# A change to a kernel

A Trainium2 kernel in raw Bass. Each change is traced through the code before it is run; then its result is given, and at the end why.

## The inputs

From the reference program:

~~~python
D_MODEL = 1024
BATCH = 1
SEQ = 512
DEPTH = 2
DEC_BATCH = 8
DEC_SEQ = 4
PAST_LEN = 2048
PAGE_SIZE = 128
N_A_LAYERS = DEPTH // 2
N_B_LAYERS = DEPTH - N_A_LAYERS
A_INNER = 2 * D_MODEL
A_HEADS = 4
A_HEAD_DIM = A_INNER // A_HEADS
A_QK_BLOCK = 4
CONV_W = 4
A_CHUNK = 64
A_PROJ_W = 4 * A_INNER + 2 * A_HEADS
B_HEADS = 16
B_KV_HEADS = 4
B_HEAD_DIM = D_MODEL // B_HEADS
B_GROUP = B_HEADS // B_KV_HEADS
B_WIDTH = B_HEADS * B_HEAD_DIM
N_BRANCH = 3
B_PROJ_W = 2 * B_WIDTH + N_BRANCH * B_HEADS
KV_PROJ_W = N_BRANCH * 2 * B_KV_HEADS * B_HEAD_DIM
ROPE_DIM = B_HEAD_DIM // 4
ROPE_THETA = 500000.0
CMP_LEN = 32
CMP_STRIDE = 16
CMP_HID = 2 * B_HEAD_DIM
SEL_BLOCK = 64
SEL_TOPN = 16
WINDOW = 512
Q_BLOCK = 128
FORCE_BONUS = 1e3
RMS_EPS = 1e-6
NEG = -1e30
kernel_name = "yoco_mlstm_nsa_decoder_step"
~~~

The reference program's inputs, by name, type and shape:

~~~text
x_prompt: float32 [1, 512, 1024]
x_sample: float32 [8, 4, 1024]
cache_kv_cmp: float32 [160, 128, 2, 4, 64]
cache_kv_sel: float32 [160, 128, 2, 4, 64]
cache_kv_win: float32 [8, 512, 2, 4, 64]
state_C: float32 [1, 8, 4, 512, 512]
state_n: float32 [1, 8, 4, 512]
state_m: float32 [1, 8, 4]
state_conv: float32 [1, 8, 3, 2048]
page_table: int32 [8, 16]
c_prompt: float32 [1, 1024]
c_sample: float32 [8, 1024]
a_norm_g: float32 [1, 1024]
a_ada_w: float32 [1, 1024, 3072]
a_ada_b: float32 [1, 3072]
a_w_in: float32 [1, 1024, 8200]
a_gate_b: float32 [1, 2, 4]
a_conv_w: float32 [1, 4, 2048]
a_conv_b: float32 [1, 2048]
a_wq: float32 [1, 512, 4, 4]
a_wk: float32 [1, 512, 4, 4]
a_hnorm_g: float32 [1, 4, 512]
a_skip: float32 [1, 2048]
a_w_out: float32 [1, 2048, 1024]
kv_norm_g: float32 [1024]
kv_ada_w: float32 [1024, 2048]
kv_ada_b: float32 [2048]
w_kv: float32 [1024, 1536]
kv_knorm_g: float32 [3, 64]
cmp_w1: float32 [2, 32, 64, 128]
cmp_b1: float32 [2, 128]
cmp_w2: float32 [2, 128, 64]
b_norm_g: float32 [1, 1024]
b_ada_w: float32 [1, 1024, 3072]
b_ada_b: float32 [1, 3072]
b_w_in: float32 [1, 1024, 2096]
b_qnorm_g: float32 [1, 64]
b_w_out: float32 [1, 1024, 1024]
~~~

## The kernel

This version passes the check below. Parts that the changes do not touch are left out, as marked.

~~~python
from contextlib import ExitStack
import concourse.bass as bass
import numpy as np
from concourse import mybir
from concourse.alu_op_type import AluOpType as ALU
F32 = mybir.dt.float32
I32 = mybir.dt.int32
ACT = mybir.ActivationFunctionType
AX = mybir.AxisListType
P = 128
D = 1024
KD = D // P
# ... lines 13 to 16 left out
TT = TP // P
AI, AH, AD = 2048, 4, 512
CW = 4
KH = AD // P
# ... lines 21 to 42 left out
def constants():
# ... lines 44 to 68 left out
    one9 = np.zeros((P, NS + 1)); one9[:, 0] = 1
# ... lines 70 to 94 left out
    both = np.arange(P)
# ... lines 96 to 109 left out
    at, cols = {}, 0
    order = [n for n in parts if n not in early] + list(early)
    for name in order:
        at[name] = (cols, parts[name][1])
        cols += parts[name][0].shape[1]
    return np.concatenate([parts[n][0] for n in order], 1), at, at[early[0]][0]
def allocator(nc, ctx, phase=""):
    def sb(name, shape, dt=F32):
        return ctx.enter_context(nc.sbuf_tensor(phase + name, list(shape), dt))
    def ps(name, shape):
        return ctx.enter_context(nc.psum_tensor(phase + name, list(shape), F32))
# ... lines 121 to 126 left out
    def sem(name):
        if not held:
            ctx.callback(give_back)
        held.append(nc.alloc_semaphore(phase + name))
        return held[-1]
    return sb, ps, sem
def hold(eng, sem, value, passed):
    eng.wait_ge(sem, value)
    eng.sem_inc(passed, 1)
def flat(ap, letters):
    return ap.rearrange(" ".join(letters) + " -> " + letters[0] + " (" + " ".join(letters[1:]) + ")")
def phase_inputs(nc, I, S):
    with ExitStack() as ctx:
        sb, ps, sem = allocator(nc, ctx, "start_")
# ... lines 141 to 158 left out
        bank = ps("bank", [P, 8, 512])
        (s_const, s_c, s_vec, s_x, s_conv, s_gw, s_n0, s_m0) = [sem(n) for n in (
            "const_in", "c_in", "vec_in", "x_in", "conv_in", "gate_in", "n0_in", "m0_in")]
        ada_in = [sem("ada_in0"), sem("ada_in1")]
        vec_t, vec_ok, c_tr, c_ok = sem("vec_transposed"), sem("vec_copied"), sem("c_transposed"), sem("c_copied")
        x_tr, x_ok = sem("x_transposed"), sem("x_copied")
        ada_mm, ada_cp, ada_tr, ada_ok = sem("ada_products"), sem("ada_copied"), sem("ada_transposed"), sem("ada_taken")
        pe_passed = sem("pe_passed")
        cv_tr, cv_ok = sem("conv_transposed"), sem("conv_copied")
        sq_ok, sum_ok, std_ok, rstd_ok = sem("squared"), sem("sums"), sem("std"), sem("rstd_ok")
        xn_ok, h_ok, hs_ok = sem("x_normed"), sem("h_prompt"), sem("h_sample")
        g_mm, g_li, g_abs, g_ln, g_rows, g_exp = [sem(n) for n in (
            "gate_products", "gate_raw", "gate_abs", "gate_log", "gate_rows", "gate_exp")]
        col_tr, col_ok, mb_mm, mb_ok, mb_exp = [sem(n) for n in (
            "columns_transposed", "columns_copied", "max_spread", "max_copied", "old_weights")]
        out_m, spill, next_in = sem("m_out"), sem("x_spilled"), sem("next_in")
        C = S.C
# ... lines 176 to 179 left out
        def _(sp):
# ... lines 181 to 197 left out
            for name, pairs in (("a_ada_w", 3), ("kv_ada_w", 2), ("b_ada_w", 3)):
                w = I[name] if len(I[name].shape) == 2 else I[name].rearrange("o k n -> (o k) n")
                w = w.rearrange("(k p) n -> p k n", p=P)
                with sp.Fori(0, pairs) as i:
                    for s in range(2):
                        sp.wait_ge(ada_mm, (i + done) * 2 + s + 1)
                        sp.dma_start(ada_w[:, s, :, :], w[:, :, bass.ds(i * 1024 + s * 512, 512)]).then_inc(
# ... lines 205 to 209 left out
            for s, region in ((0, 0), (1, 1)):
                sp.wait_ge(ada_mm, 2 + 15 + s)
                sp.dma_start(ada_w[:, s, :, :], w_next[:, :, region * AI:region * AI + AD]).then_inc(next_in, 16)
# ... lines 213 to 225 left out
        def _(pe):
            pe.sem_inc(ada_mm, 2)
# ... lines 228 to 313 left out
        def _(act):
# ... lines 315 to 321 left out
            act.dma_start(S.n0[1:, :], I["state_n"].rearrange("o n h d -> (o n) (h d)")).then_inc(s_n0, 16)
            act.sem_inc(ada_cp, 2)
# ... lines 324 to 358 left out
        def _(dve):
            dve.sem_inc(ada_ok, 2)
            dve.sem_inc(ada_tr, 2)
# ... lines 362 to 380 left out
            def ada(first, end, norms):
                with dve.Fori(first, end) as i:
                    for s in range(2):
                        dve.wait_ge(ada_tr, i * 2 + s + 3)
                        dve.tensor_tensor(S.ada[:, bass.ds(i * 8 + 4 * s, 4), :],
                                          bank[:, 4 + s, 0:36].rearrange("p (m n) -> p m n", m=4),
                                          bc(S.vec[:, bass.ds(i * 8 + 4 * s, 4)], 2, 9), ALU.add).then_inc(ada_ok, 1)
# ... lines 388 to 397 left out
            dve.tensor_tensor(hs, hs, bc(S.ada[:, 0:8, 1:], 3, TS_), ALU.add).then_inc(hs_ok, 1)
            ada(3, 5, ((1, 32, 72),))
            dve.wait_ge(g_mm, 1)
            for g, b, r in ((0, 2, LI), (1, 6, LF)):
                dve.tensor_scalar(rows[:, r, 0:TP], bank[0:AH, b, :], gate_b[:, g:g + 1], None, ALU.add)
                last = dve.tensor_scalar(rows[:, r, TP:T], bank[0:AH, 3, SS * (g + 1):SS * (g + 2)], gate_b[:, g:g + 1], None,
                                         ALU.add)
# ... lines 405 to 408 left out
            dve.tensor_tensor_scan(rows[:, B, :], C("keep"), rows[:, LF, :], 0.0, ALU.mult, ALU.add)
# ... lines 410 to 418 left out
            dve.tensor_tensor_scan(m_ext[:, 0:T], C("cut"), rows[:, V, :], -BIG, ALU.add, ALU.max)
            dve.tensor_copy(m_ext[:, T:], m0[:, 1:])
            dve.drain()
            dve.tensor_tensor(rows[:, LN, :], m_ext[:, 0:T], rows[:, B, :], ALU.add)
# ... lines 423 to 435 left out
            dve.tensor_copy(S.w_old9[:, :], bank[0:9, 7, 64:64 + AH])
# ... lines 437 to 447 left out
def phase_mlstm(nc, I, S):
    with ExitStack() as ctx:
        sb, ps, sem = allocator(nc, ctx, "mlstm_")
# ... lines 451 to 457 left out
        v = sb("v", [P, TT, AD]); vs = sb("vs", [P, AD])
        og = sb("og", [P, TT, AD]); ogs = sb("ogs", [SS, AD])
        kw = sb("kw", [P, TT, AD]); kwd = sb("kwd", [P, P])
# ... lines 461 to 463 left out
        cring = sb("cring", [P, 3, KH, AD])
        cg = sb("cg", [P, KH, 27])
        cur = sb("cur", [P, 3, 5]); curv = sb("curv", [P, 7, KH]); cur_old = sb("cur_old", [P, NS])
        den = sb("den", [P, 5]); ssum = sb("ssum", [P, 5]); junk = sb("junk", [P, AD])
        xs_e = sb("xs_e", [SS, SS]); st_s = sb("st_s", [SS, SS])
        bank = ps("bank", [P, 8, 512])
# ... lines 470 to 473 left out
        strips = flat(kt[:, :, :], "pkt")[:, 0:AD]
        o_strips = flat(acc[:, :, :], "pkx")[:, 0:AD]
        names = """sts_ok xc_mm xc_ok hist_ok acc_ok xconv_ok v_mm v_ok conv_tr convst_ok cg_ok
            z_mm z_ok o_mm o_ok bd_ok q_mm q_ok qks_mm qs_ok k_mm k_ok kw_mm kw_ok s_mm st_ok
            ss_mm decay_arg decay_ok den_mm num_mm num_ok cp_mm cp_ok n_mm n_ok kwn_ok outer_mm c_new nums_mm strips_ok vs_mm vs_ok os_mm os_ok
            total_mm hx_ok sum_ok hn_ok hns_ok hn_tr hn_used hns_tr hns_used act_ok""".split()
        E = {n: sem(n) for n in names}
        w_in = [sem("w_in0"), sem("w_in1")]
        c_in = [sem(f"c_in{i}") for i in range(3)]
        c_out, c_free, conv_free, act_free = [sem(n) for n in ("c_out", "c_free", "conv_free", "act_free")]
        outs, conv_out, act_out, next_in, rep_in = [sem(n) for n in ("small_out", "conv_out", "act_out", "next_in", "rep_in")]
        pool_passed, pe_passed = sem("pool_passed"), sem("pe_passed")
        convst = sb("convst", [27, AD])
        C = S.C
        PAIR = 2 * KH
        RING = NS + 1
        LOADS = [[n for n in range(NS) if n % 3 == s] for s in range(3)]
        big = ([(E["xc_ok"], 4, i) for i in range(4)] + [(E["v_ok"], 5, i) for i in range(4)]
# ... lines 492 to 506 stand in the diff
        w_dram = I["a_w_in"][0].rearrange("(k p) n -> p k n", p=P)
        c_dram = I["state_C"].rearrange("o n h (k p) e -> p (o n h) k e", p=P)
        cs_dram = I["o_Cs"].rearrange("o n h (k p) e -> p (o n h) k e", p=P)
        cp_dram = I["o_Cp"].rearrange("o n h (k p) e -> p (o n h) k e", p=P)
        @block.sync
        def _(sp):
# ... lines 513 to 515 left out
            for slot in w_in:
                sp.sem_inc(slot, 16)
            def load(h, slot, region, busy, count):
                sp.wait_ge(busy, count)
                sp.dma_start(win[:, slot, :, :], w_dram[:, :, bass.ds(h * AD + region * AI, AD)]).then_inc(w_in[slot], 16)
            def of_head(h):
                load(h, 0, 3, E["xc_mm"], h * 4 + 4)
                load(h, 1, 2, E["v_mm"], h * 5 + 5)
                for n in range(NS):
                    sp.wait_ge(c_free, h * RING + n + 1)
                    sp.dma_start(cring[:, n % 3, :, :], c_dram[:, bass.ds(h + n * AH, 1), :, :].rearrange(
                        "p a k e -> p (a k) e")).then_inc(c_in[n % 3], 16)
            with sp.Fori(0, AH - 1) as h:
                of_head(h)
                load(h + 1, 0, 0, E["z_mm"], h * PAIR + PAIR)
                load(h + 1, 1, 1, E["o_mm"], h * 5 + 5)
            of_head(AH - 1)
            wo = I["a_w_out"][0].rearrange("(k p) n -> p k n", p=P)
            for slot, (busy, n) in enumerate(((E["z_mm"], PAIR), (E["o_mm"], 5))):
                sp.wait_ge(busy, AH * n)
                sp.dma_start(S.stage[:, slot * KD * 512:(slot + 1) * KD * 512].rearrange("p (k n) -> p k n", k=16),
                             wo[:, :, slot * 256:(slot + 1) * 256]).then_inc(next_in, 16)
            sp.wait_ge(next_in, 32)
            sp.wait_ge(rep_in, 16 * (KH - 1))
            sp.wait_ge(E["n_ok"], AH + 1)
            sp.dma_start(I["o_np"].rearrange("o n h d -> (o n) (h d)"), S.n0[0:1, :]).then_inc(outs, 16)
            sp.dma_start(I["o_ns"].rearrange("o n h d -> (o n) (h d)"), S.n0[1:, :]).then_inc(outs, 16)
            sp.wait_ge(outs, 32)
        @block.gpsimd
        def _(pool):
            pool.sem_inc(c_free, 3)
            pool.sem_inc(conv_free, 1)
            pool.sem_inc(act_free, 1)
            with pool.Fori(0, AH) as h:
                hold(pool, E["sts_ok"], h + 1, pool_passed)
                hist = xpad[:, :, XW:].rearrange("p k (n x) -> p k n x", n=NS)
                c0 = S.conv0[:, bass.ds(h * (KH * 24), KH * 24)].rearrange("p (k n j) -> p k n j", k=KH, n=NS)
# ... lines 553 to 560 left out
                pool.dma_start(I["o_convp"][0, 0, :, bass.ds(h * AD, AD)], convst[0:3, :]).then_inc(conv_out, 16)
                pool.dma_start(I["o_convs"].rearrange("o n j c -> (o n j) c")[:, bass.ds(h * AD, AD)],
# ... lines 563 to 565 left out
                for n in range(NS):
                    if n > 1:
                        hold(pool, E["outer_mm"], h * 32 + 4 * (n - 1), pool_passed)
                    pool.tensor_scalar(kwn[:, n % 2, :], kwd[:, :], C("seq_of")[:, n:n + 1], None, ALU.mult).then_inc(
# ... lines 570 to 572 left out
                    if n > 0:
                        hold(pool, E["c_new"], h * 32 + 4 * n, pool_passed)
                        pool.dma_start(cs_dram[:, bass.ds(h + (n - 1) * AH, 1), :, :].rearrange("p a k e -> p (a k) e"),
# ... lines 576 to 578 left out
                pool.dma_start(cs_dram[:, bass.ds(h + (NS - 1) * AH, 1), :, :].rearrange("p a k e -> p (a k) e"),
                               cring[:, (NS - 1) % 3, :, :]).then_inc(c_out, 16)
                hold(pool, c_out, h * (16 * RING) + 16 * NS, c_free)
                hold(pool, E["cp_ok"], h * 4 + 4, pool_passed)
                pool.dma_start(cp_dram[:, bass.ds(h, 1), :, :].rearrange("p a k e -> p (a k) e"),
                               cring[:, NS % 3, :, :]).then_inc(c_out, 16)
                hold(pool, E["act_ok"], h + 1, pool_passed)
                pool.dma_start(S.act_scratch[:, bass.ds(h * KH, KH), :], szt[:, :, :]).then_inc(act_out, 16)
                hold(pool, c_out, h * (16 * RING) + 16 * RING, c_free)
                hold(pool, act_out, h * 16 + 16, act_free)
        @block.tensor
        def _(pe):
# ... lines 591 to 602 stand in the diff
                    if p >= 2:
# ... lines 604 to 610 stand in the diff
                    for o, at in ((take_big("xc", i), 0), (take_small("xc", i), HALF)):
                        for k in range(KD):
                            last = pe.matmul(o[:, 0:HALF], win[:, 0, k, i * P:(i + 1) * P], S.h[:, k, at:at + HALF],
                                             start=(k == 0), stop=(k == KD - 1))
# ... lines 615 to 621 left out
                pe.wait_ge(w_in[1], h * 32 + 16)
                sample_strips(take_small("vs"), 1, E["vs_mm"])
# ... lines 624 to 629 left out
                pe.matmul(take_small("vfold"), C("fold4"), strips, start=True, stop=True).then_inc(E["v_mm"], 1)
                pe.wait_ge(E["cg_ok"], h + 1)
                o = take_small("conv")
# ... lines 633 to 637 left out
                o_s = take_small("qks")
# ... lines 639 to 643 left out
                for j, (kind, mm) in enumerate((("q", E["q_mm"]), ("k", E["k_mm"]))):
                    for i in range(KH):
                        o = take_big(kind, i)
                        pe.matmul(o, bd[:, j, i, :], xconv[:, i, 0:TP], start=True, stop=True).then_inc(mm, 1)
                o = take_small("kwd")
# ... lines 649 to 651 left out
                for a in range(TT):
                    o = take_big("kw", a)
# ... lines 654 to 657 left out
                def gate_z(j):
                    i, half = j // 2, j % 2
                    o = take_small("z", j)
# ... lines 661 to 664 left out
                def gate_o(i):
                    o = take_small("o", i)
# ... lines 667 to 673 left out
                def state(n):
                    pe.wait_ge(c_in[n % 3], h * 16 * len(LOADS[n % 3]) + 16 * (LOADS[n % 3].index(n) + 1))
                    if n == 0:
                        pe.wait_ge(E["qs_ok"], h + 1)
                    for k in range(KH):
                        last = pe.matmul(bank[k * SS:(k + 1) * SS, 6, :], qn[:, k, n * SS:(n + 1) * SS], cring[:, n % 3, k, :],
                                         start=(n == 0), stop=(n == NS - 1), skip_group_check=True)
                    last.then_inc(E["nums_mm"], 1)
                    pe.wait_ge(E["kwn_ok"], h * 8 + n + 1)
                    if n == 0:
                        pe.wait_ge(E["v_ok"], h * 5 + 5)
                    for k in range(KH):
                        o = take_big("outer", n * KH + k)
                        pe.matmul(o, kwn[k * SS:(k + 1) * SS, n % 2, :], vs[k * SS:(k + 1) * SS, :], start=True,
                                  stop=True).then_inc(E["outer_mm"], 1)
                pe.wait_ge(w_in[0], h * 32 + 32)
                for j in range(PAIR):
                    gate_z(j)
                    if j % 2 == 1:
                        state(j // 2)
                pe.wait_ge(w_in[1], h * 32 + 32)
                sample_strips(take_small("os"), 1, E["os_mm"])
                for i in range(TT):
                    gate_o(i)
                    state(TT + i)
# ... lines 699 to 701 left out
                o = take_small("ss")
# ... lines 703 to 711 left out
                hold(pe, E["sts_ok"], h + 2, pe_passed)
# ... lines 713 to 726 left out
                for a in range(TT):
                    o = take_big("num", a)
                    for s in range(a + 1):
                        w = st[:, XE[s] + (a - s) * P:XE[s] + (a - s + 1) * P]
# ... lines 731 to 748 stand in the diff
                    for a in range(TT):
                        last = pe.transpose(o[:, a * P:(a + 1) * P], og[:, a, i * P:(i + 1) * P], ident)
                    last.then_inc(E["hn_tr"], 1)
                o = take_small("hns")
                hold(pe, E["hns_ok"], h + 1, pe_passed)
# ... lines 754 to 759 stand in the diff
                act.wait_ge(E["sts_ok"], h + 1)
                for i in range(KH):
                    act.wait_ge(E["xc_mm"], h * 4 + i + 1)
                    second = bank[:, b_small("xc", i), 0:HALF]
                    act.copy(xpad[:, i, CW - 1:CW - 1 + HALF], bank[:, b_big("xc", i), 0:HALF])
# ... lines 765 to 769 left out
                act.copy(strips, bank[:, b_small("vs"), :]).then_inc(E["vs_ok"], 1)
# ... lines 771 to 779 left out
                act.copy(convst[:, :], bank[0:27, b_small("conv"), :]).then_inc(E["convst_ok"], 1)
# ... lines 781 to 783 left out
                for i in range(KH):
                    act.wait_ge(E["k_mm"], h * 4 + i + 1)
                    act.mul(kt[:, i, 0:TP], bank[:, b_big("k", i), :], AD ** -0.5).then_inc(E["k_ok"], 1)
# ... lines 787 to 790 left out
                for j in range(PAIR):
                    act.wait_ge(E["z_mm"], h * PAIR + j + 1)
                    at = j % 2 * HALF
                    act.activation(szt[:, j // 2, at:at + HALF], bank[:, b_small("z", j), 0:HALF], ACT.Silu).then_inc(E["z_ok"], 1)
                act.wait_ge(E["os_mm"], h + 1)
                act.copy(o_strips, bank[:, b_small("os"), :]).then_inc(E["os_ok"], 1)
                for i in range(TT + 1):
                    act.wait_ge(E["o_mm"], h * 5 + i + 1)
                    o = bank[:, b_small("o", i), :]
                    if i < TT:
                        act.activation(og[:, i, :], o, ACT.Sigmoid).then_inc(E["o_ok"], 1)
                    else:
                        act.activation(ogs[:, :], o[0:SS, :], ACT.Sigmoid).then_inc(E["o_ok"], 1)
# ... lines 804 to 808 left out
                act.activation(ssum[0:SS, TT:TT + 1], ssum[0:SS, TT:TT + 1], ACT.Sqrt, scale=1.0 / AD,
# ... lines 810 to 814 left out
                act.activation(ssum[:, 0:TT], ssum[:, 0:TT], ACT.Sqrt, scale=1.0 / AD, bias=C("eps")[:, 0:1]).then_inc(
                    E["sum_ok"], 1)
                act.wait_ge(c_free, h * RING + RING)
                for i in range(KH):
                    act.wait_ge(E["cp_mm"], h * 4 + i + 1)
                    act.copy(cring[:, NS % 3, i, :], bank[:, b_big("cp", i), :]).then_inc(E["cp_ok"], 1)
        @block.vector
        def _(dve):
            dve.memset(qn[:, :, :], 0.0)
            dve.drain()
            dve.sem_inc(E["sts_ok"], 1)
            dve.sem_inc(E["n_ok"], 1)
            dve.sem_inc(E["hns_used"], 1)
            dve.sem_inc(E["hn_used"], 4)
            with dve.Fori(0, AH) as h:
                dve.tensor_copy(cur[:, :, 0:TT], S.cols[:, bass.ds(h, 1), :, 0:TT].rearrange("p o j a -> p (o j) a"))
                dve.tensor_copy(cur[0:SS, :, TT:TT + 1], S.cols[0:SS, bass.ds(h, 1), :, TT:TT + 1].rearrange(
                    "p o j a -> p (o j) a"))
                dve.tensor_copy(cur_old[:, :], S.w_old[:, bass.ds(h, 1), :].rearrange("p o n -> p (o n)"))
                dve.tensor_copy(curv[:, :, :], S.vec[:, 88:200].rearrange("p (r k) -> p r k", k=16)[:, :, bass.ds(h * KH, KH)])
                for j in range(2):
                    dve.tensor_tensor(bd[:, j].rearrange("p k (g c) -> p k g c", c=4),
                                      bc(S.wq[:, j, bass.ds(h * KH, KH), :], 2, 32),
# ... lines 838 to 842 left out
                for j in range(CW):
                    for i in range(KH):
                        if j == 0:
                            dve.tensor_scalar(acc[:, i, 0:w], xpad[:, i, 0:w], curv[:, 0, i:i + 1], None, ALU.mult)
                        else:
                            dve.scalar_tensor_tensor(acc[:, i, 0:w], xpad[:, i, j:j + w], curv[:, j, i:i + 1],
                                                     acc[:, i, 0:w], ALU.mult, ALU.add)
# ... lines 850 to 855 left out
                dve.tensor_copy(vs[:, :], bank[:, b_small("vfold"), :]).then_inc(E["v_ok"], 1)
                dve.wait_ge(E["cg_ok"], h + 1)
                for s in range(TT):
                    dve.tensor_scalar(xe[:, XE[s]:XE[s] + TP - s * P], S.mb[:, bass.ds(h, 1), s * P:TP].rearrange("p o t -> p (o t)"),
                                      cur[:, 0, s:s + 1], 0.0, ALU.subtract, ALU.max)
                dve.tensor_scalar(xs_e[:, :], S.mb[0:SS, bass.ds(h, 1), TP:T].rearrange("p o t -> p (o t)"), cur[0:SS, 0, TT:TT + 1], 0.0,
# ... lines 862 to 864 left out
                o = bank[:, b_small("qks"), 0:KH * SS].rearrange("p (k s) -> p k s", k=KH)
                dve.tensor_copy(qt[:, :, TP:T], o)
                dve.tensor_scalar(kt[:, :, TP:T], bank[:, b_small("qks"), KH * SS:2 * KH * SS].rearrange("p (k s) -> p k s", k=KH),
                                  AD ** -0.5, None, ALU.mult)
                o4 = o.rearrange("p k (n t) -> p k n t", n=NS)
                qd = qn[:, :, :].rearrange("p k (n x) -> p k n x", n=NS)[:, :, :, 0:TS_]
                for k in range(KH):
                    dve.tensor_tensor(qd[:, k], o4[:, k], S.w_inter[:, bass.ds(h, 1), :].rearrange(
# ... lines 873 to 875 left out
                n0h = S.n0t[:, bass.ds(h * (KH * 9), KH * 9)].rearrange("p (k n) -> p k n", k=KH)[:, :, 1:9]
# ... lines 877 to 880 left out
                dve.tensor_copy(cur[:, 1, TT:TT + 1], S.cols[:, bass.ds(h, 1), 1, TT:TT + 1].rearrange("p o a -> p (o a)"))
                dve.drain()
                dve.wait_ge(E["kw_mm"], h * 5 + 1)
                dve.tensor_scalar(kwd[:, :], bank[:, b_small("kwd"), 0:P], AD ** -0.5, cur[:, 1, TT:TT + 1], ALU.mult,
                                  ALU.mult).then_inc(E["kw_ok"], 1)
                for i in range(TT):
                    dve.wait_ge(E["kw_mm"], h * 5 + i + 2)
                    dve.tensor_scalar(kw[:, i, :], bank[:, b_big("kw", i), :], AD ** -0.5, cur[:, 1, i:i + 1], ALU.mult,
# ... lines 889 to 894 left out
                for n in range(NS):
                    for k in range(KH):
                        dve.wait_ge(E["outer_mm"], h * 32 + n * KH + k + 1)
                        c = cring[:, n % 3, k, :]
                        dve.scalar_tensor_tensor(c, c, cur_old[:, n:n + 1], bank[:, b_big("outer", n * KH + k), :],
                                                 ALU.mult, ALU.add).then_inc(E["c_new"], 1)
                dve.wait_ge(E["ss_mm"], h + 1)
                dve.tensor_tensor(st_s[:, :], bank[0:SS, b_small("ss"), 0:SS], xs_e[:, :], ALU.mult)
# ... lines 903 to 907 left out
                dve.drain().then_inc(E["sts_ok"], 1)
# ... lines 909 to 927 left out
                for a in range(TT):
                    dve.wait_ge(E["num_mm"], h * 4 + a + 1)
                    dve.scalar_tensor_tensor(og[:, a, :], bank[:, b_big("num", a), :], den[:, a:a + 1], og[:, a, :],
# ... lines 931 to 937 left out
                    dve.tensor_scalar(xconv[:, i, :], xconv[:, i, :], curv[:, 6, i:i + 1], None, ALU.mult)
                dve.wait_ge(E["sum_ok"], h * 2 + 2)
                dve.reciprocal(ssum[:, 0:TT], ssum[:, 0:TT])
                dve.drain()
# ... lines 942 to 953 stand in the diff
                                             xconv[:, i, 0:TP], ALU.mult, ALU.add).then_inc(E["hn_used"], 1)
                dve.wait_ge(E["hns_tr"], h + 1)
                for i in range(KH):
                    last = dve.scalar_tensor_tensor(xconv[:, i, TP:T], bank[:, b_small("hns"), i * SS:(i + 1) * SS],
                                                    curv[:, 5, i:i + 1], xconv[:, i, TP:T], ALU.mult, ALU.add)
# ... lines 959 to 964 stand in the diff
    dve.tensor_tensor(t, x, x, ALU.mult)
    dve.drain()
    s = ss[0:rows, 0:tiles * heads]
    dve.tensor_reduce(s, t.rearrange("p a h d -> p (a h) d"), AX.X, ALU.add)
# ... lines 969 to 987 left out
    dve.tensor_tensor(x2, parts[2], parts[3], ALU.add)
    dve.drain()
def phase_project(nc, I, S):
    with ExitStack() as ctx:
        sb, ps, sem = allocator(nc, ctx, "proj_")
# ... lines 993 to 995 left out
        at = KD * T + (TT + 1) * BW
# ... lines 997 to 1002 left out
        ss = sb("ss", [P, 5 * 8])
        rstd = sb("rstd", [P, T])
        norm_g = sb("norm_g", [P, 4, BD])
        strips = sb("strips", [P, 512])
# ... lines 1007 to 1016 stand in the diff
                 + [(E["q_ok"], b * 5 + a + 1) for b in range(2) for a in range(TT)] + [(E["z_ok"], i + 1) for i in range(8)]
                 + [(E["g_ok"], i + 1) for i in range(5)])
        n_before = {"kv": 0, "q": 12, "z": 20, "g": 28}
        trs = ([("k", br, pr) for br in (1, 2) for pr in range(2)] + [("ks",)] + [("q", hp) for hp in range(8)] + [("qs",)])
        block = ctx.enter_context(nc.Block())
        def bank_of(kind, i):
            return bank[:, (n_before[kind] + i) % 4, :]
        @block.sync
        def _(sp):
            wo = I["a_w_out"][0].rearrange("(k p) n -> p k n", p=P)
            slot_k16 = [wring[:, s, :].rearrange("p (k n) -> p k n", k=16) for s in range(2)]
# ... lines 1028 to 1030 left out
            sp.dma_start(S.x1[:, :, :], S.x_scratch).then_inc(E["x_in"], 16)
            for slot in w_in:
                sp.sem_inc(slot, 16)
            sp.dma_start(flat(norm_g[:, 0:3, :], "pad"), I["kv_knorm_g"].rearrange("a d -> (a d)").partition_broadcast(P)).then_inc(
                E["small_in"], 16)
# ... lines 1036 to 1044 stand in the diff
                    ("q", 1): (E["q_mm"], 10)}
            for c, (kind, b) in enumerate(chunks):
                if c < 2:
                    sp.wait_ge(E["wo_mm"], 4 + 2 * (c + 1))
                else:
                    sp.wait_ge(*done[chunks[c - 2]])
                if kind != "z":
                    src = (w_kv if kind == "kv" else w_b)[:, :, b * 512:(b + 1) * 512]
                    sp.dma_start(slot_k8[c % 2], src).then_inc(w_in[c % 2], 16)
                else:
                    for g in range(G):
                        for h in range(2):
                            src = w_b[:, :, bass.ds(BW + b * 512 + (h * G + g) * BD, BD)]
                            sp.dma_start(slot_k8[c % 2][:, :, bass.ds((g * 2 + h) * BD, BD)], src).then_inc(w_in[c % 2], 16)
            sp.dma_start(I["o_win_s"][:, 0:WIN - TS_].rearrange("n r c h d -> n (r c h d)"),
                         I["cache_kv_win"][:, TS_:].rearrange("n r c h d -> n (r c h d)")).then_inc(E["win_copy"], 16)
# ... lines 1061 to 1089 left out
            sp.wait_ge(E["win_copy"], 16)
            sp.wait_ge(E["rows_in"], 16 * 2 * BKV)
        @block.gpsimd
        def _(pool):
            pool.memset(S.kv[:, TT, :, :], 0.0).then_inc(E["zero_ok"], 1)
# ... lines 1095 to 1097 left out
            pool.memset(qn[:, TT, :], 0.0).then_inc(E["zero_ok"], 1)
        @block.tensor
        def _(pe):
            ident = C("ident")
            for s in range(2):
                pe.wait_ge(w_in[s], 16)
            for k in range(16):
                if k % KH == 0:
                    pe.wait_ge(act_parts[k // KH], 16)
                for b in range(4):
                    w = wring[:, b // 2, k * 256 + b % 2 * P:k * 256 + (b % 2 + 1) * P]
                    for o, at in ((bank[:, b, :], 0), (bank[:, 4 + b, :], HALF)):
# ... lines 1110 to 1122 stand in the diff
            pe.wait_ge(E["x_new"], 8)
            for k in range(KD):
                pe.wait_ge(E["sq_ok"], k + 1)
                for half in range(2):
                    last = pe.matmul(bank[:, 4 + half, 0:HALF], C("ones"), xn[:, k, half * HALF:(half + 1) * HALF],
                                     start=(k == 0), stop=(k == KD - 1))
            last.then_inc(E["sums"], 1)
            def take(kind, i):
                p = n_before[kind] + i
                if p >= 4:
# ... lines 1133 to 1139 stand in the diff
                    pe.wait_ge(E["h_bs_ok"], 1)
                h = h_kv if kind == "kv" else h_b
                if kind != "z":
                    mm = E["kv_mm"] if kind == "kv" else E["q_mm"]
                    for a in range(TT):
                        o = take(kind, b * TT + a)
# ... lines 1146 to 1150 left out
                        if a == 1:
                            if c == 0:
                                pe.wait_ge(E["h_kvs_ok"], 1)
                            else:
                                pe.wait_ge(E["strip_ok"], c)
# ... lines 1156 to 1159 left out
                            last.then_inc(E["strip_mm"], 1)
                    pe.wait_ge(E["strip_ok"], c + 1)
# ... lines 1162 to 1184 left out
            for j, it in enumerate(trs):
# ... lines 1186 to 1195 left out
                elif it[0] == "ks":
# ... lines 1197 to 1200 left out
                elif it[0] == "q":
# ... lines 1202 to 1208 left out
        def _(act):
# ... lines 1210 to 1227 left out
            def strip_out(c):
                act.wait_ge(E["strip_mm"], c + 1)
                if c > 0:
                    act.wait_ge(E["kv_mm"] if c <= 3 else E["q_mm"], 5 * c if c <= 3 else 5 * (c - 3))
                act.copy(strips[:, :], bank[:, 6, :]).then_inc(E["strip_ok"], 1)
            for c in range(3):
                strip_out(c)
            for n in range(2):
                act.wait_ge(E["k_sum"], n + 1)
                act.activation(ss[:, 0:20], ss[:, 0:20], ACT.Sqrt, scale=1.0 / BD, bias=C("eps")[:, 0:1]).then_inc(
                    E["k_root"], 1)
            act.wait_ge(E["zero_ok"], 2)
# ... lines 1240 to 1247 left out
            def q_root(n):
                act.wait_ge(E["q_sum"], n + 1)
                act.activation(ss[:, 0:40], ss[:, 0:40], ACT.Sqrt, scale=1.0 / BD, bias=C("eps")[:, 0:1]).then_inc(
# ... lines 1251 to 1275 left out
        def _(dve):
            dve.wait_ge(E["x_in"], 16)
            with dve.Fori(0, 2) as i:
                for b in range(4):
                    dve.wait_ge(E["wo_mm"], i * 4 + b + 1)
# ... lines 1281 to 1290 left out
                    dve.tensor_tensor(x, x, t, ALU.add).then_inc(E["x_new"], 1)
# ... lines 1292 to 1297 left out
            for j, (h, sh, ok) in enumerate(((h_kv, 24, E["h_kvs_ok"]), (h_b, 40, E["h_bs_ok"]))):
# ... lines 1299 to 1302 left out
                dve.tensor_tensor(hs, hs, bc(S.ada[:, sh:sh + 8, 1:], 3, TS_), ALU.add).then_inc(ok, 1)
            dve.wait_ge(E["zero_ok"], 1)
# ... lines 1305 to 1321 left out
def compress_pe(pe, E, it, M, piece, xt, hid, w1, w2, kcv, bank, ident, weights_in=0, between=None):
    for c in range(2):
# ... lines 1324 to 1340 left out
        if weights_in and c == 0:
            pe.wait_ge(E["w_in"], weights_in)
# ... lines 1343 to 1356 left out
def compress_act(act, E, it, M, xt, hid, b1, ss, bank, eps, between=None):
# ... lines 1358 to 1373 left out
    act.activation(ss[0:M - 1, 0:BKV], ss[0:M - 1, 0:BKV], ACT.Sqrt, scale=1.0 / BD, bias=eps[0:M - 1, 0:1]).then_inc(
        E["kc_root"], 1)
def compress_dve(dve, E, it, M, xt, kcv, ss, tmp, g, C, bank, between=None, last_piece=None):
# ... lines 1377 to 1400 left out
def load_blocks(pool, I, blk, name, out, loaded):
    src = I[name].rearrange("g (m p) c h d -> (g m) (p c h d)", p=CST)
    pool.indirect_dma_start(out, None, src, bass.IndirectOffsetOnAxis(ap=blk[:, 0:1], axis=0)).then_inc(loaded, 16)
def phase_prompt(nc, I, S):
    with ExitStack() as ctx:
        sb, ps, sem = allocator(nc, ctx, "prompt_")
# ... lines 1407 to 1417 left out
        ss = sb("ss", [P, 8])
# ... lines 1419 to 1426 left out
        bank = ps("bank", [P, 8, 512])
        names = (COMPRESS_SEMS + """ rows_in page_in w_in kct_tr kct_ok vcr_in vcr_zero sc_mm max_ok exp_ok p_ok tr pt_a pt_d
            pv_mm o_ok b1_in b1_tr c_arg c_exp c_ok coef_ok spill""").split()
        E = {n: sem(n) for n in names}
        C = S.C
# ... lines 1432 to 1449 left out
        def _(sp):
            sp.dma_start(b1r[:, :], I["cmp_b1"]).then_inc(E["b1_in"], 16)
            for c in range(2):
                sp.dma_start(S.w1[:, c], I["cmp_w1"][c].rearrange("(k q) d e -> (q d) k e", q=2)).then_inc(E["w_in"], 16)
                sp.dma_start(S.w2[:, c], I["cmp_w2"][c]).then_inc(E["w_in"], 16)
            sp.dma_start(S.kg0[:, :], I["kv_knorm_g"][0].partition_broadcast(P)).then_inc(E["w_in"], 16)
# ... lines 1456 to 1493 left out
        def _(pe):
# ... lines 1495 to 1543 left out
            def values(u):
# ... lines 1545 to 1547 left out
                if g == "c":
                    pe.sem_inc(E["pv_mm"], 1)
# ... lines 1550 to 1552 left out
                if first and m >= 2:
                    pe.wait_ge(E["o_ok"], m - 1)
# ... lines 1555 to 1577 left out
        def _(act):
# ... lines 1579 to 1607 left out
            for u in range(N + 4):
# ... lines 1609 to 1616 left out
                if u - 4 in last_of_pair:
                    pr, g = last_of_pair[u - 4]
                    act.wait_ge(E["pv_mm"], u - 3)
                    act.copy(S.ot[:, pr * G + g, 0:TP], bank[:, o_bank(pr, g), :]).then_inc(E["o_ok"], 1)
# ... lines 1621 to 1715 left out
def phase_sample(nc, I, S):
    with ExitStack() as ctx:
        sb, ps, sem = allocator(nc, ctx, "sample_")
        M = PAST // CST
        R = BH * TS_
# ... lines 1721 to 1735 left out
        at = 0
# ... lines 1737 to 1761 left out
        ss = sb("ss", [P, 8])
        bank = ps("bank", [P, 8, 512])
# ... lines 1764 to 1766 left out
        E = {n: sem(n) for n in names}
        C = S.C
# ... lines 1769 to 1774 left out
        last = Fills(BACK_KEYS + BACK_P, *last_at)
# ... lines 1776 to 1790 left out
        def _(sp):
            win_src = I["cache_kv_win"].rearrange("n (a p) c h d -> n p a (c h d)", p=P)
            sp.dma_start(winr[:, :, :], win_src[0:1].rearrange("o p a c -> p (o a) c")).then_inc(E["win_in"], 16)
            with sp.Fori(1, NS) as n:
                sp.wait_ge(E["pv_mm"], n)
                sp.dma_start(winr[:, :, :], win_src[bass.ds(n, 1)].rearrange("o p a c -> p (o a) c")).then_inc(E["win_in"], 16)
# ... lines 1797 to 2083 left out
        def _(dve):
# ... lines 2085 to 2097 left out
            def attend(seg, n, with_next):
# ... lines 2099 to 2115 left out
                dve.tensor_tensor(s[:, HW:HW + SS], bank[:, 10 % 3, HW + SS:HW + 2 * SS], hidden, ALU.add).then_inc(E["out_d"], 1)
# ... lines 2117 to 2132 left out
                dve.tensor_tensor(imp[:, :], bank[:, 4, 0:NSEL], C("forced"), ALU.add).then_inc(E["top_in"], 1)
# ... lines 2134 to 2190 left out
                dve.tensor_reduce(o_all[:, bass.ds(n, 1), :].rearrange("p o d -> p (o d)"),
                                  acc[:, :, :, :].rearrange("p b h d -> p d (b h)"), AX.X, ALU.add).then_inc(E["o2_ok"], 1)
# ... lines 2193 to 2203 left out
def phase_output(nc, I, S):
    with ExitStack() as ctx:
        sb, ps, sem = allocator(nc, ctx, "out_")
# ... lines 2207 to 2209 left out
        bank = ps("bank", [P, 8, 512])
        names = "x_in prod mm x_new tr y_ok outs".split()
        E = {n: sem(n) for n in names}
        C = S.C
# ... lines 2214 to 2283 left out
        S = Shared()
        S.const, S.n_late = sb("const", [P, n_late]), n_late
        def C(name):
            at, shape = const_at[name]
            w = int(np.prod(shape[1:]))
            table, at = (S.const, at) if at < n_late else (S.const1, at - n_late)
            ap = table[0:shape[0], at:at + w]
            if len(shape) == 3:
                ap = ap.rearrange("p (a b) -> p a b", a=shape[1])
            return ap
        S.C = C
        S.x_scratch = nc.dram_tensor("x_scratch", (P, KD, T), F32, kind="Internal").ap()
        S.act_scratch = nc.dram_tensor("act_scratch", (P, AI // P, T), F32, kind="Internal").ap()
        S.g_scratch = nc.dram_tensor("g_scratch", (SS, 3 * BH), F32, kind="Internal").ap()
        S.g_rows = nc.dram_tensor("g_rows", (P // 2, NS, 3), F32, kind="Internal").ap()
        S.stage = sb("stage", [P, 2 * KD * 512])
        S.blocks = sb("blocks", [P, NS], I32)
        S.blk = sb("blk", [P, 1], I32)
        S.vec = sb("vec", [P, 200])
        S.ada = sb("ada", [P, 64, NS + 1])
        S.gs = sb("gs", [P, 3, KD, NS + 1])
# ... lines 2305 to 2309 left out
            S.n0 = sb("n0", [NS + 1, AI]); S.n0t = sb("n0t", [P, 144])
            S.mb = sb("mb", [P, AH, T]); S.m0b = sb("m0b", [P, AH, NS])
            S.w_inter = sb("w_inter", [P, AH, SS]); S.w_old = sb("w_old", [P, AH, NS])
            S.w_old9 = sb("w_old9", [NS + 1, AH]); S.w_cur = sb("w_cur", [NS + 1, 1])
# ... lines 2314 to 2319 left out
        S.x1 = sb("x1", [P, KD, T])
        S.sz = sb("sz", [P, KD, T])
        S.qs = sb("qs", [P, 2, G, SS])
        S.kts = sb("kts", [P, 2, 2, SS])
        S.area = sb("area", [P, 3 * KD, T])
        area = flat(S.area[:, :, :], "pkt")
        S.ot = S.area[:, 0:KD, :]
        n_w1 = 2 * 16 * P
        S.w1 = area[:, KD * T:KD * T + n_w1].rearrange("p (c k e) -> p c k e", c=2, k=16)
        S.spare = area[:, KD * T + n_w1:]
        S.grow = sb("grow", [P, NS, 3])
        S.g_dup = [S.g_rows.rearrange("(h t) n b -> h t n b", t=TS_)[:, t] for t in range(TS_)]
        S.kvs = sb("kvs", [SS, 3 * 2 * BKV * BD])
        S.kg0 = sb("kg0", [P, BD])
        S.b1 = sb("b1", [P, 2]); S.w2 = sb("w2", [P, 2, BD])
# ... lines 2335 to 2348 left out
    arrays, I = {}, {}
# ... lines 2350 to 2352 left out
        I[name] = nc.dram_tensor(f"in_{name}", a.shape, mybir.dt.from_np(a.dtype), kind="ExternalInput").ap()
    table, at, n_late = constants()
# ... lines 2355 to 2357 left out
        I[name] = nc.dram_tensor(name, shape, F32, kind="ExternalOutput").ap()
# ... lines 2359 to 2361 left out
~~~

## The check

Each version is built for the chip and then run in the instruction-level simulator with its race detector on. The run must end, and the outputs must be finite and agree with the reference within bounds. A version can fail by a data race, a semaphore race, a deadlock, NaN or inf, wrong values, a read of memory that it has not written, or a refusal by the build. The simulator fills memory that was never written with NaN and refuses most reads of bytes that still belong to an earlier tile.

## Change 1, to the kernel above

~~~diff
--- before.py
+++ after.py
@@ -492,15 +492,16 @@
                + [(E["q_ok"], 4, i) for i in range(4)] + [(E["k_ok"], 4, i) for i in range(4)]
                + [(E["kw_ok"], 5, 1 + i) for i in range(4)] + [(E["c_new"], 32, i) for i in range(32)]
                + [(E["st_ok"], 4, i) for i in range(4)] + [(E["num_ok"], 4, i) for i in range(4)]
-               + [(E["cp_ok"], 4, i) for i in range(4)] + [(E["hn_used"], 4, i) for i in range(4)])
-        AT = {"xc": 0, "v": 4, "q": 8, "k": 12, "kw": 16, "outer": 20, "s": 52, "num": 56, "cp": 60, "hn": 64}
+               + [(E["cp_ok"], 4, 0), (E["cp_ok"], 4, 1)] + [(E["hn_used"], 4, 4 + i) for i in range(4)]
+               + [(E["cp_ok"], 4, 2), (E["cp_ok"], 4, 3)])
+        AT = {"xc": 0, "v": 4, "q": 8, "k": 12, "kw": 16, "outer": 20, "s": 52, "num": 56, "cp": 60, "hn": 62}
         small = ([(E["xc_ok"], 4, i) for i in range(4)] + [(E["vs_ok"], 1, 0), (E["v_ok"], 5, 4), (E["convst_ok"], 1, 0), (E["qs_ok"], 1, 0),
                  (E["kw_ok"], 5, 0)] + [(E["z_ok"], PAIR, i) for i in range(PAIR)] + [(E["os_ok"], 1, 0)]
-                 + [(E["o_ok"], 5, i) for i in range(5)] + [(E["sts_ok"], 1, 1), (E["n_ok"], 1, 1), (E["hns_used"], 1, 1)])
+                 + [(E["o_ok"], 5, i) for i in range(5)] + [(E["sts_ok"], 1, 1), (E["hns_used"], 1, 1), (E["n_ok"], 1, 1)])
         SMALL = {"xc": 0, "vs": 4, "vfold": 5, "conv": 6, "qks": 7, "kwd": 8, "z": 9, "os": 9 + PAIR, "o": 10 + PAIR,
-                 "ss": 15 + PAIR, "n": 16 + PAIR, "hns": 17 + PAIR}
+                 "ss": 15 + PAIR, "hns": 16 + PAIR, "n": 17 + PAIR}
         def b_big(kind, i=0):
-            return (AT[kind] + i) % 4
+            return (AT[kind] + i + (4 if kind == "cp" and i >= 2 else 0)) % 4
         def b_small(kind, i=0):
             return 4 + (SMALL[kind] + i) % 2
         block = ctx.enter_context(nc.Block())
@@ -591,12 +592,12 @@
             ident = C("ident")
             with pe.Fori(0, AH) as h:
                 def take_big(kind, i=0):
-                    p = AT[kind] + i
+                    p = AT[kind] + i + (4 if kind == "cp" and i >= 2 else 0)
                     if p >= 4:
                         s, n, at = big[p - 4]
                         pe.wait_ge(s, h * n + at + 1)
-                    else:
-                        pe.wait_ge(E["hn_used"], h * 4 + p + 1)
+                    elif p < 2:
+                        pe.wait_ge(E["hn_used"], h * 4 + p + 3)
                     return bank[:, p % 4, :]
                 def take_small(kind, i=0):
                     p = SMALL[kind] + i
@@ -604,7 +605,7 @@
                         s, n, at = small[p - 2]
                         pe.wait_ge(s, h * n + at + 1)
                     else:
-                        pe.wait_ge(E["n_ok"] if p == 0 else E["hns_used"], h + 1)
+                        pe.wait_ge(E["hns_used"] if p == 0 else E["n_ok"], h + 1)
                     return bank[:, 4 + p % 2, :]
                 pe.wait_ge(w_in[0], h * 32 + 16)
                 for i in range(KH):
@@ -731,18 +732,13 @@
                         last = pe.matmul(o, w, v[:, s, :], start=(s == 0), stop=(s == a))
                     last.then_inc(E["num_mm"], 1)
                 pe.wait_ge(E["kw_ok"], h * 5 + 5)
-                for i in range(KH):
+                def state(i):
                     o = take_big("cp", i)
                     for a in range(TT):
                         last = pe.matmul(o, kw[:, a, i * P:(i + 1) * P], v[:, a, :], start=(a == 0), stop=(a == TT - 1))
                     last.then_inc(E["cp_mm"], 1)
-                o = take_small("n")
-                for a in range(TT):
-                    pe.matmul(o[0:9, :], C("one9"), kw[:, a, :], start=(a == 0), stop=False)
-                for k in range(KH):
-                    last = pe.matmul(o[0:9, k * P:(k + 1) * P], C("seq_of9")[:, k, :], kwd[:, :], start=False,
-                                     stop=(k == KH - 1))
-                last.then_inc(E["n_mm"], 1)
+                state(0)
+                state(1)
                 pe.wait_ge(E["hn_ok"], h + 1)
                 for i in range(KH):
                     o = take_big("hn", i)
@@ -754,6 +750,16 @@
                 for i in range(KH):
                     last = pe.transpose(o[:, i * SS:(i + 1) * SS], ogs[:, i * P:(i + 1) * P], ident[0:SS, 0:SS])
                 last.then_inc(E["hns_tr"], 1)
+                state(2)
+                state(3)
+                o = take_small("n")
+                for a in range(TT):
+                    pe.matmul(o[0:9, :], C("one9"), kw[:, a, :], start=(a == 0), stop=False)
+                for k in range(KH):
+                    last = pe.matmul(o[0:9, k * P:(k + 1) * P], C("seq_of9")[:, k, :], kwd[:, :], start=False,
+                                     stop=(k == KH - 1))
+                last.then_inc(E["n_mm"], 1)
+                pe.wait_ge(E["cp_ok"], h * 4 + 4)
         @block.scalar
         def _(act):
             with act.Fori(0, AH) as h:
@@ -942,12 +948,6 @@
                 for a in range(TT):
                     dve.tensor_scalar(og[:, a, :], og[:, a, :], ssum[:, a:a + 1], None, ALU.mult)
                 dve.drain().then_inc(E["hn_ok"], 1)
-                dve.wait_ge(E["n_mm"], h + 1)
-                n_h = S.n0[:, bass.ds(h * AD, AD)]
-                dve.tensor_copy(S.w_cur[:, :], S.w_old9[:, bass.ds(h, 1)])
-                dve.drain()
-                dve.scalar_tensor_tensor(n_h, n_h, S.w_cur[:, 0:1], bank[0:9, b_small("n"), :], ALU.mult,
-                                         ALU.add).then_inc(E["n_ok"], 1)
                 for i in range(KH):
                     dve.wait_ge(E["hn_tr"], h * 4 + i + 1)
                     dve.scalar_tensor_tensor(xconv[:, i, 0:TP], bank[:, b_big("hn", i), :], curv[:, 5, i:i + 1],
@@ -959,6 +959,12 @@
                 last.then_inc(E["hns_used"], 1)
                 dve.drain()
                 dve.tensor_tensor(szt[:, :, :], xconv[:, :, :], szt[:, :, :], ALU.mult).then_inc(E["act_ok"], 1)
+                dve.wait_ge(E["n_mm"], h + 1)
+                n_h = S.n0[:, bass.ds(h * AD, AD)]
+                dve.tensor_copy(S.w_cur[:, :], S.w_old9[:, bass.ds(h, 1)])
+                dve.drain()
+                dve.scalar_tensor_tensor(n_h, n_h, S.w_cur[:, 0:1], bank[0:9, b_small("n"), :], ALU.mult,
+                                         ALU.add).then_inc(E["n_ok"], 1)
 def norm_rope(dve, x, heads, tmp, ss, g, cos, sin, summed, rooted, n):
     rows, tiles = x.shape[0], x.shape[1]
     t = tmp[0:rows, 0:tiles * heads * BD].rearrange("p (a h d) -> p a h d", a=tiles, h=heads)
@@ -1007,10 +1013,11 @@
         bank = ps("bank", [P, 8, 512])
         names = """x_in rows_in small_in wo_mm x_new sq_ok sums std_ok xn_ok h_kv_ok h_kvs_ok h_b_ok h_bs_ok kv_mm kv_ok q_mm
             q_ok z_mm z_ok g_mm g_ok k_sum k_root k_done q_sum q_root q_done tr tr_ok outs g_out g_back
-            win_copy zero_ok strip_mm strip_ok""".split()
+            win_copy zero_ok strip_mm strip_ok wo_head""".split()
         E = {n: sem(n) for n in names}
         w_in = [sem("w_in0"), sem("w_in1")]
         act_parts = [sem(f"act_in{i}") for i in range(4)]
+        wo_in = [sem(f"wo_in{i}") for i in range(4)]
         C = S.C
         chunks = [("kv", b) for b in range(3)] + [("q", b) for b in range(2)] + [("z", b) for b in range(2)]
         items = ([(E["kv_ok"], b * 5 + a + 1) for b in range(3) for a in range(TT)]
@@ -1036,9 +1043,11 @@
             sp.dma_start(norm_g[:, 3, :], I["b_qnorm_g"].rearrange("a d -> (a d)").partition_broadcast(P)).then_inc(
                 E["small_in"], 16)
             sp.dma_start(gw[:, :, :], I["b_w_in"][0, :, 2 * BW:].rearrange("(k p) g -> p k g", p=P)).then_inc(E["small_in"], 16)
-            for s in range(2):
-                sp.wait_ge(E["wo_mm"], 2 * (s + 1))
-                sp.dma_start(slot_k16[s], wo[:, :, 512 + s * 256:768 + s * 256]).then_inc(w_in[s], 16)
+            for k in range(4):
+                sp.wait_ge(*((E["wo_head"], k + 1) if k < 3 else (E["wo_mm"], 4)))
+                for s in range(2):
+                    sp.dma_start(slot_k16[s][:, k * KH:(k + 1) * KH, :],
+                                 wo[:, k * KH:(k + 1) * KH, 512 + s * 256:768 + s * 256]).then_inc(wo_in[k], 16)
             w_kv = I["w_kv"].rearrange("(k p) n -> p k n", p=P)
             w_b = I["b_w_in"][0].rearrange("(k p) n -> p k n", p=P)
             done = {("kv", 0): (E["kv_mm"], 5), ("kv", 1): (E["kv_mm"], 10), ("kv", 2): (E["kv_mm"], 15), ("q", 0): (E["q_mm"], 5),
@@ -1110,13 +1119,16 @@
                         last = pe.matmul(o[:, 0:HALF], w, act_in[:, k, at:at + HALF], start=(k == 0), stop=(k == 15))
                     if k == 15:
                         last.then_inc(E["wo_mm"], 1)
+                    elif k % KH == KH - 1 and b == 3:
+                        last.then_inc(E["wo_head"], 1)
             for s in range(2):
-                pe.wait_ge(w_in[s], 32)
                 for j in range(2):
                     b = 2 * s + j
                     pe.wait_ge(E["x_new"], b + 1)
                     for o, at in ((bank[:, b, :], 0), (bank[:, 4 + b, :], HALF)):
                         for k in range(16):
+                            if s == 0 and j == 0 and at == 0 and k % KH == 0:
+                                pe.wait_ge(wo_in[k // KH], 32)
                             w = wring[:, s, k * 256 + j * P:k * 256 + (j + 1) * P]
                             last = pe.matmul(o[:, 0:HALF], w, act_in[:, k, at:at + HALF], start=(k == 0), stop=(k == 15))
                     last.then_inc(E["wo_mm"], 1)
@@ -1133,7 +1145,7 @@
                     pe.wait_ge(*items[p - 4])
                 return bank_of(kind, i)
             for c, (kind, b) in enumerate(chunks):
-                pe.wait_ge(w_in[c % 2], 32 + 16 * (c // 2 + 1) + (112 if kind == "z" else 0))
+                pe.wait_ge(w_in[c % 2], 16 + 16 * (c // 2 + 1) + (112 if kind == "z" else 0))
                 w = wring[:, c % 2, :].rearrange("p (k n) -> p k n", k=KD)
                 if c == 3:
                     pe.wait_ge(E["h_b_ok"], 1)
~~~

### Trace

1. The hunks, in diff order.
- `big`/`AT`: release order becomes cp0, cp1, hn0..3, cp2, cp3; `AT["hn"]` is 62. `small`/`SMALL`: hns 24, n 25 (PAIR = 8). `b_big` adds 4 for cp2 and cp3.
- `take_big`: the same offset; the wrap wait exists only for p < 2, with `h * 4 + p + 3`.
- `take_small`: p 0 waits `hns_used`, p 1 waits `n_ok`.
- PE: `state` is redefined as a cp helper; cp2, cp3 and n move after the hns transposes; a final `cp_ok` wait is added.
- DVE: the `n_mm` block moves after `act_ok`.
- Project names: `wo_head` and `wo_in0..3` are added.
- Project sync: eight quarter loads of `wo` replace two.
- Project PE: `wo_head` increments, `wo_in` waits, the `w_in` 32 wait removed.
- Chunk waits: base 32 becomes 16.

2. Big positions. xc 0-3, v 4-7, q 8-11, k 12-15, kw 16-19, outer 20-51, s 52-55, num 56-59, cp0/1 60/61, hn 62-65, cp2/3 66/67. The list has 4·5 + 32 + 4 + 4 + 2 + 4 + 2 = 68 entries, matching. Banks: cp0 0, cp1 1, hn0 2, hn1 3, hn2 0, hn3 1, cp2 2, cp3 3.

3. Does each take wait for the right reader? hn0 uses `big[58]`, `num_ok` at h·4+3, the reader of num2 in bank 2. hn1 uses `num_ok` h·4+4. hn2 uses `big[60]`, `cp_ok` h·4+1, and hn3 `cp_ok` h·4+2. cp2 uses `big[62]` = `(hn_used, 4, 4)`, so h·4+5. DVE starts with `dve.sem_inc(E["hn_used"], 4)`, so reading hn0 of trip h makes 4+4h+1, exactly that. cp3 waits 4h+6, the hn1 read. These agree.

4. Wrap to the next trip. Bank 0 was last hn2: xc0 of trip h waits 4h+3, and hn2 of trip h-1 gives 4+4(h-1)+3 = 4h+3. xc1 waits 4h+4, hn3. For h = 0 the initial 4 meets 3 and 4. For h = 3 the values 15 and 16 are met by trip 2. xc2 and xc3 now take no wait from `take_big`, while their banks 2 and 3 held cp2 and cp3. The added `pe.wait_ge(E["cp_ok"], h * 4 + 4)` ends the trip after ScalarE has copied all four, so no PE write meets that read.

5. Small positions. xc 0-3, vs 4, vfold 5, conv 6, qks 7, kwd 8, z 9-16, os 17, o 18-22, ss 23, hns 24, n 25. hns, bank 4, waits `small[22]`, `o_ok` h·5+5, the last o. n, bank 5, waits `small[23]`, `sts_ok` h+2, which DVE raises by a drain after multiplying the ss product. Next trip xc0 in bank 4 waits `hns_used` h+1 and xc1 in bank 5 waits `n_ok` h+1; both start at 1. The swapped readers use `b_small`, so they follow.

6. Does redefining `state` break the outer products? The body is traced once; `state(j // 2)` and `state(TT + i)` run before the new `def`, and the calls `state(0)`..`state(3)` come after it. Each call binds the function current at that point.

7. Circular waits. PE does cp0, cp1, then `hn_ok`. DVE reaches `hn_ok` after `sum_ok` h·2+2, raised by ScalarE ahead of its cp copies. ScalarE's cp copy waits `c_free` h·9+9, raised by Pool after output DMAs that need only `c_new`. So cp_ok 1 and 2 arrive, hn2 and hn3 follow, and DVE consumes hn and hns. cp2, cp3 need hn0, hn1 consumed. DVE's `n_mm` wait now sits after both `hns_used` and `act_ok`, neither of which needs n. Pool waits `cp_ok` h·4+4 before its activation DMA; no DVE wait of the same trip printed before hn depends on that. No loop closes.

8. Later reads of inputs. cp2, cp3 and n read `kw`, `kwd` and `v` late. DVE rewrites `kw` and `kwd` next trip, after its own `n_mm` wait; matmuls complete in program order, as the Trainium skill on TensorE says, so the n increment covers cp2 and cp3. `v` is refilled from a next-trip product; the copy line is left out, but `v_mm` is raised by PE instructions behind the reads. `cring[:, 2]` is reloaded at n = 2 of the next trip only at `c_free` (h+1)·9+3, meaning 3 initial plus all nine of trip h, including the cp DMA behind `cp_ok`.

9. PSUM flags. n starts with `start=(a == 0)` on all 512 columns of its bank and accumulates after; the skill page on PSUM says such a start clears only its own bank and quadrants. Open groups elsewhere sit in other banks, so nothing is cleared under them.

10. DVE neighbours. The `tensor_copy` to `S.w_cur` keeps its `dve.drain()` before the reader. The drain also retires the szt product before the next trip writes. The following `cur` copies touch neither `w_cur` nor `n_h`. `sp` waits `n_ok` AH+1 = 5: initial 1 plus 4, still the last update.

11. Project loads, first pass. `wo_head` rises at k = 3, 7, 11 with b = 3, on the second-half matmul; k = 15 takes the `if`, giving `wo_mm` 4. Sync waits 1, 2, 3, then `wo_mm` 4, and overwrites rows 4k..4k+3 of both slots. In-order matmul completion means all four b have read those rows. Shapes: [128, 4, 256] on both sides, columns 512+256s to 768+256s, top 1024. `wo`, `slot_k16` and `KH` exist in scope.

12. Second pass. Each `wo_in[k]` gets two DMAs, 32; the wait is for 32, the full total, so the shared-semaphore hazard that the DMA page warns of does not arise. The waits stand at s = 0, j = 0, at = 0, k = 0, 4, 8, 12; everything later, including slot 1, follows on PE. Sync needs only first-pass counts, so no deadlock. Chunk 0 overwrites slot 0 at `wo_mm` 6, when b = 0, 1 of pass two are done, hence all `wo_in` seen. Chunk 1 waits 8.

13. Chunk counts. `w_in` starts at 16 by `sp.sem_inc(slot, 16)` and no longer gets the wo load. Slot 0: c0 32, c2 48, c4 64, c6 64+8·16 = 192; formula 16+64+112 = 192. Slot 1: c1 32, c3 48, c5 176; formula 16+48+112 = 176. c = 0 gives 16+16 = 32. All exact. Another `w_in` user inside left-out lines cannot be excluded. Five more semaphores bring the project phase to about 47.

14. Weighing. No count, bank or order disagrees in the printed lines. The riskiest new access is xc2/xc3 writing banks 2 and 3 with no wait from `take_big`; `pe.wait_ge(E["cp_ok"], h * 4 + 4)` covers it. The next is the quarter overwrite of `wring`, closed by `wo_head`. The forecast is that the version passes.

Verdict before the run: it passes the check (chance of passing: 91 in 100).

### Result

The version passed the check. It also gave the right result on a Trainium2 chip.

## Why change 1 passed

A near version failed with a data race:

~~~text
PsumBankConflict: PSUM bank conflict (core 0): PE WRITE(mlstm_bank) and the earlier DVE READ(mlstm_bank) both use PSUM bank 2, partitions 0-31, and nothing orders them: the earlier instruction is DVE instruction #184 and engine PE is only synchronized with DVE instructions through #183.
[cut]
~~~

From that version to this one (the hunks that bear on the fault; 6 others are left out):

~~~diff
--- before.py
+++ after.py
@@ -493,5 +493,5 @@
                + [(E["kw_ok"], 5, 1 + i) for i in range(4)] + [(E["c_new"], 32, i) for i in range(32)]
                + [(E["st_ok"], 4, i) for i in range(4)] + [(E["num_ok"], 4, i) for i in range(4)]
-               + [(E["cp_ok"], 4, 0), (E["cp_ok"], 4, 1)] + [(E["hn_used"], 4, i) for i in range(4)]
+               + [(E["cp_ok"], 4, 0), (E["cp_ok"], 4, 1)] + [(E["hn_used"], 4, 4 + i) for i in range(4)]
                + [(E["cp_ok"], 4, 2), (E["cp_ok"], 4, 3)])
         AT = {"xc": 0, "v": 4, "q": 8, "k": 12, "kw": 16, "outer": 20, "s": 52, "num": 56, "cp": 60, "hn": 62}
@@ -593,10 +593,10 @@
             with pe.Fori(0, AH) as h:
                 def take_big(kind, i=0):
-                    p = AT[kind] + i
+                    p = AT[kind] + i + (4 if kind == "cp" and i >= 2 else 0)
                     if p >= 4:
                         s, n, at = big[p - 4]
                         pe.wait_ge(s, h * n + at + 1)
-                    else:
-                        pe.wait_ge(E["hn_used"], h * 4 + p + 1)
+                    elif p < 2:
+                        pe.wait_ge(E["hn_used"], h * 4 + p + 3)
                     return bank[:, p % 4, :]
                 def take_small(kind, i=0):
@@ -760,4 +760,5 @@
                                      stop=(k == KH - 1))
                 last.then_inc(E["n_mm"], 1)
+                pe.wait_ge(E["cp_ok"], h * 4 + 4)
         @block.scalar
         def _(act):
~~~

The likeliest break was `state(2)` writing bank 2 while the vector engine still reads hn0 there. With the offset of 4, cp2 is position 66 and waits on `big[62]`, `(E["hn_used"], 4, 4 + i)` with i = 0, so `hn_used` ≥ 4h+5. The counter starts at 4 and trip h adds four, so 4h+5 is exactly the hn0 read. cp3 likewise waits for 4h+6.

The near version lacked both halves. Its `p = AT[kind] + i` made cp2 position 62: the bank was still 2, but the wait was `big[58]`, the third `num_ok`, which says nothing about hn0. Its entry `(E["hn_used"], 4, i)` asked for only 4h+1, already met at the start of the trip, so the offset alone would not have helped.

The message reports a PE write and an earlier DVE read in bank 2, with PE ordered through #183 but not #184. Likely #183 is the last `og` `tensor_scalar` before the `hn_ok` drain and #184 the hn0 read printed next.

In the wrap, `elif p < 2` with `p + 3` covers xc0 and xc1, and `pe.wait_ge(E["cp_ok"], h * 4 + 4)` guards xc2 and xc3 against the scalar engine's reads; dropping that wait alone is not run. The rule, from the PSUM skill page and the message: two engines on one bank and quadrant need an order.

The trace in hindsight. The forecast was right. Step 3 decided it: `hn_used` 4h+5 for cp2, recounted as 4+4h+1. Step 4 holds too: 4(h-1)+4+3 = 4h+3 for xc0, and the end `cp_ok` wait covers xc2 and xc3. The 68 entries and the chunk counts 192 and 176 also recount.

Step 14 is false in "closed by `wo_head`": that covers quarters 0 to 2, while the fourth waits `(E["wo_mm"], 4)`, as step 11 had it.

Step 7 (Pool's `c_free` increments), step 8 (the `v` refill) and step 13 (other `w_in` users) rested partly on left-out lines. The pass settles these for the simulator, and the chip result was right as well.

To carry over. When PSUM bank turns are reordered inside a loop, check for every take that its wait, or one ahead of it on the same engine, names the engine that read that bank's last tenant, or one that had itself waited for that read, and that the count, with the semaphore's initial value included, is first reached by that very read, by a later compute instruction or drain of the reader's engine, or by an instruction behind the other engine's wait, the wrap to the next trip included.
